# A change to a kernel

A Trainium2 kernel in raw Bass. Each change is traced through the code before it is run; then its result is given, and at the end why.

## The inputs

From the reference program:

~~~python
D_MODEL = 1024
BATCH = 1
SEQ = 1024
DEPTH = 1
GRID_W = 64
CTX_LEN = 256
H_A = 8
KV_A = 2
G_A = H_A // KV_A
DH_A = 64
WINDOW = 128
BLOCK = 128
BAND = BLOCK + 2 * WINDOW
H_B = 8
NOPE_B = 64
ROPE_B = 32
V_B = 64
Q_RANK = 384
KV_RANK = 256
MLA_SCALE = (NOPE_B + ROPE_B) ** -0.5
W_QA = H_A * DH_A
W_KA = KV_A * DH_A
W_VA = KV_A * DH_A
IN_WIDTHS = (W_QA, W_KA, W_VA, Q_RANK, KV_RANK, ROPE_B)
IN_DIM = sum(IN_WIDTHS)
SPLIT_POINTS = tuple(int(v) for v in np.cumsum(IN_WIDTHS)[:-1])
MIX_DIM = H_A * DH_A + H_B * V_B
N_EXPERTS = 16
CAP_FACTOR = 2
D_FF = 512
ROPE_BASE = 10000.0
EPS = 1e-6
CHUNK = 64
GDN_HEADS = 4
GDN_DK = 128
GDN_DV = 128
GDN_CONV = 4
ATT_HEADS = 8
ATT_DH = 64
ATT_BAND = 9
REL_CLIP = 128
D_FF_2 = 2816
FFN_CONV = 3
KEY_A = GDN_HEADS * GDN_DK
VAL_A = GDN_HEADS * GDN_DV
WIDTH_B = ATT_HEADS * ATT_DH
IN_SIZES = (KEY_A, KEY_A, VAL_A, VAL_A, GDN_HEADS, GDN_HEADS,
            WIDTH_B, WIDTH_B, WIDTH_B, D_MODEL, D_MODEL)
D_IN = sum(IN_SIZES)
def setup_inputs(seed=0):
    out = dict(first_inputs(seed))
    for name, value in second_inputs(seed + 1).items():
        if name != "x":
            out[name + "_2"] = value
    return out
def setup_inputs(seed=0):
    import zlib
    import numpy as np
    out = dict(_drawn_inputs(seed))
    spreads = {}
    factors = {'ctx': 2.696,
     'b_mod': 6.66,
     'norm_attn': 8.0,
     'norm_ffn': 6.896,
     'sink': 8.0,
     'q_norm': 8.0,
     'kv_norm': 8.0,
     'w_q_up': 2.856,
     'norm_mix_w_2': 4.714,
     'gdn_norm_w_2': 7.558,
     'norm_ffn_w_2': 13.36,
     'conv_ffn_b_2': 14.256,
     'norm_final_w_2': 7.48,
     'rel_bias_2': 3.419}
    for name, (base, spread) in spreads.items():
        noise = np.random.default_rng([zlib.crc32(name.encode()), seed]).standard_normal(out[name].shape)
        drawn = base * np.exp(spread * noise) if base else spread * noise
        out[name] = __import__('jax').numpy.asarray(drawn.astype(out[name].dtype))
    for name, factor in factors.items():
        out[name] = (out[name] * factor).astype(out[name].dtype)
    return out
~~~

## The kernel

This version passes the check below. Parts that the changes do not touch are left out, as marked.

~~~python
import numpy as np
import concourse.bass as bass
from concourse import mybir
F32 = mybir.dt.float32
BF16 = mybir.dt.bfloat16
U32 = mybir.dt.uint32
I32 = mybir.dt.int32
ALU = mybir.AluOpType
ACT = mybir.ActivationFunctionType
AX = mybir.AxisListType
P = 128
D = 1024
KD = D // P
SEQ, CTX = 1024, 256
NT, NC = SEQ // P, CTX // P
NK = NT + NC
# ... lines 17 to 48 left out
        self.ps = nc.alloc_psum_tensor("banks", [P, 8 * BANK], F32)
# ... lines 50 to 61 left out
    def area(self, name, at, *shape, dtype=F32, parts=P):
        n = int(np.prod(shape)) * (2 if dtype == BF16 else 4) // 4
        assert at + n <= self.words, (name, at, n, self.words)
        return self.nc.alloc_sbuf_tensor_at(name, [parts, *shape], dtype, offset=self.base + 4 * at)
    def bank(self, b, n=BANK):
        return self.ps[:, BANK * b:BANK * b + n]
def transpose_groups(c, name, groups, ident):
    nc = c.nc
    tp, by_act, by_dve = (c.sem(f"{name}_{x}") for x in ("transposed", "out_act", "out_dve"))
    with nc.Block(no_gpsimd_drain=True) as block:
        @block.tensor
        def _(pe):
            for i, (pieces, target, _, _) in enumerate(groups):
                if i >= 8:
                    pe.wait_ge((by_act, by_dve)[i % 2], (i - 8) // 2 + 1)
                for j, piece in enumerate(pieces):
                    m = target.shape[0]
                    last = nc.tensor.transpose(c.ps[0:m, BANK * (i % 8) + P * j:BANK * (i % 8) + P * j + P],
                                               piece, ident[:, :])
                last.then_inc(tp, 1)
        @block.scalar
        def _(act):
            for i in range(0, len(groups), 2):
                pieces, target, scale, shift = groups[i]
                act.wait_ge(tp, i + 1)
                src = c.ps[0:target.shape[0], BANK * (i % 8):BANK * (i % 8) + P * len(pieces)]
                nc.scalar.activation(target, src, ACT.Identity, scale=1.0 if scale is None else scale,
                                     bias=0.0 if shift is None else shift).then_inc(by_act, 1)
        @block.vector
        def _(dve):
            for i in range(1, len(groups), 2):
                pieces, target, scale, shift = groups[i]
                dve.wait_ge(tp, i + 1)
                src = c.ps[0:target.shape[0], BANK * (i % 8):BANK * (i % 8) + P * len(pieces)]
                if shift is not None:
                    ins = nc.vector.tensor_scalar(target, src, scale, shift, ALU.mult, ALU.add)
# ... lines 98 to 104 left out
        last = nc.tensor.matmul(out[32 * (q % 4):32 * (q % 4) + 32, :], silu[:, q, :], w[:, q, :], start=q < 4, stop=q >= 4, skip_group_check=True)
    return last
def first_rows(c, k, d, x, later_x, ring, part):
# ... lines 108 to 112 left out
    with nc.Block(no_gpsimd_drain=True) as block:
# ... lines 114 to 149 left out
        def _(pe):
# ... lines 151 to 161 left out
            for q in range(KD):
                if q == 4:
                    pe.wait_ge(scales, 1)
                for j in range(4):
                    last = nc.tensor.transpose(c.bank(q)[:, P * j:P * j + P], x[:, j, P * q:P * q + P], k.ident[:, :])
# ... lines 167 to 191 left out
def project_in(c, k, d, x, junk, slab, part):
# ... lines 193 to 195 left out
    mm, vec, copied, sq, scaled, sd, rs, link, turn = (c.sem(f"in_{s}") for s in
# ... lines 197 to 213 left out
    with nc.Block(no_gpsimd_drain=True) as block:
# ... lines 215 to 225 left out
        def _(pe):
            def turn(slot):
                for i in (2 * slot, 2 * slot + 1):
                    t0, n, q = groups[i]
                    pe.wait_ge(normed, t0 + n - 4)
                    if i >= 2:
                        pe.wait_ge((by_act, by_dve)[i % 2], i // 2)
                    for j in range(n):
                        last = nc.tensor.transpose(bank_of(i)[:, P * j:P * j + P], x[:, t0 - 4 + j, P * q:P * q + P], k.ident[:, :])
                    last.then_inc(turned, 1)
# ... lines 236 to 255 left out
            for t in range(NK):
# ... lines 257 to 262 left out
                for cut, (i, a, b) in enumerate(cuts):
# ... lines 264 to 273 left out
                    if cut < len(slots.get(t, ())):
                        turn(slots[t][cut])
# ... lines 276 to 282 left out
        def _(dve):
            step = Chain(dve, turn)
# ... lines 285 to 318 left out
            def turned_out(slot):
                i = 2 * slot + 1
                dve.wait_ge(turned, i + 1)
                scale, shift = factors(i)
                nc.vector.tensor_scalar(target(i), bank_of(i), scale, shift, ALU.mult, ALU.add).then_inc(by_dve, 1)
# ... lines 324 to 354 left out
        def _(act):
# ... lines 356 to 363 left out
            def turned_out(slot):
                i = 2 * slot
                act.wait_ge(turned, i + 1)
                scale, shift = factors(i)
                nc.scalar.activation(target(i), bank_of(i), ACT.Identity, scale=scale, bias=shift).then_inc(by_act, 1)
# ... lines 369 to 463 left out
class Pair:
    def __init__(self, q, keys, values, out, masks=(), sink=None, bias=None):
        self.q, self.keys, self.values, self.out = q, keys, values, out
        self.masks, self.sink, self.bias = masks, sink, bias
        self.tiles = len(values[0])
def attend_pairs(c, k, name, pairs, bufs, bias_in=None, before=None):
# ... lines 470 to 473 left out
    prob, probT, col, pre = bufs
# ... lines 475 to 477 left out
    for s, pair in enumerate(pairs):
        mine = []
        for i, a in enumerate(range(0, 2 * pair.tiles, 4)):
# ... lines 481 to 483 left out
            pieces.append((s, a, min(4, 2 * pair.tiles - a), e, by[e]))
        of_pair.append(mine)
    def second(u):
        return 2 * BANK if pairs[u].tiles <= 4 else 2 * BANK - P
# ... lines 488 to 490 left out
    def both(u):
        at = SET * BANK * (u % 2)
        return c.ps[:, at:at + 2 * second(u)].rearrange("p (e m) -> p e m", e=2)[:, :, 0:P * pairs[u].tiles]
# ... lines 494 to 508 left out
    def tile_of(s, i):
        pair = pairs[s]
        return prob[:, s % 3, i // pair.tiles, P * (i % pair.tiles):P * (i % pair.tiles) + P]
    with nc.Block(no_gpsimd_drain=True) as block:
# ... lines 513 to 515 left out
        def _(pe):
            def turn(s, part):
                for g in of_pair[s][part]:
                    _, a, m, _, _ = pieces[g]
                    pe.wait_ge(evened, 2 * s + 1 + (a + m - 1) // pairs[s].tiles)
                    if use_of_piece[g] >= 2:
                        pe.wait_ge(*freed[use_of_piece[g] - 2])
                    for j in range(m):
                        last = nc.tensor.transpose(turn_bank(g, P * m)[:, P * j:P * j + P], tile_of(s, a + j), k.ident[:, :])
                    last.then_inc(turned, 1)
            n_apart = 0
            for s in range(-2, n + 1):
                u = s + 2
                if u < n:
# ... lines 530 to 533 left out
                    for e, a, key in pair.keys:
                        m = key.shape[-1]
                        bank = (e * second(u) + a) // BANK
                        if pair.tiles > 4 and e == 1 and a == 0:
# ... lines 538 to 541 left out
                        if pair.tiles > 4 and e == 0 and a == BANK:
# ... lines 543 to 548 left out
                if 0 <= s < n:
                    turn(s, slice(0, 2))
                if s >= 1:
# ... lines 552 to 559 left out
                    tiles = pairs[v].tiles
                    for j in range(tiles):
                        for e in range(2):
                            last = nc.tensor.matmul(out[64 * e:64 * e + 64, :], pairs[v].values[e][j],
                                             probT[:, v % 2, P * (e * tiles + j):P * (e * tiles + j) + P],
                                             start=j == 0, stop=j == tiles - 1, skip_group_check=True)
                    last.then_inc(mixed, 1)
                if 0 <= s < n:
                    turn(s, slice(2, 3))
# ... lines 569 to 577 left out
        def _(dve):
# ... lines 579 to 586 left out
            for s in range(-2, n + 1):
                u = s + 2
                if u < n:
# ... lines 590 to 597 left out
                    else:
# ... lines 599 to 602 left out
                        m = P * pair.tiles
                        for e in range(2):
                            step.put(nc.vector.tensor_tensor_reduce(out=pre[:, u % 2, e, 0:m], in0=scores(u, e, 0, m), in1=pair.bias[e],
                                                                    scale=1.0, scalar=NEG, op0=ALU.add, op1=ALU.max,
                                                                    accum_out=st[:, 0, e:e + 1]))
                        step.wait()
                        nc.vector.tensor_scalar(st[:, 1, :], st[:, 0, :], -1.0, None, ALU.mult).then_inc(negmax, 1)
                    if u:
                        inverse(u - 1)
                if u == n:
                    inverse(n - 1)
                if s >= 1:
                    v = s - 1
                    dve.wait_ge(mixed, v + 1)
                    nc.vector.tensor_copy(pairs[v].out, product(v)).then_inc(taken, 1)
                if 0 <= s < n:
                    piece_out(dve, s, 1, nc.vector.tensor_copy, out_dve)
        @block.gpsimd
        def _(pool):
            for s, pair in enumerate(pairs):
                m = P * pair.tiles
                pool.wait_ge(inverted, s + 1)
                for e in range(2):
                    nc.gpsimd.tensor_tensor(prob[:, s % 3, e, 0:m], prob[:, s % 3, e, 0:m], col[:, s % 4, 0, e:e + 1].to_broadcast([P, m]),
                                            ALU.mult).then_inc(evened, 1)
        @block.scalar
        def _(act):
            for s in range(-2, n):
                if s >= 0:
                    piece_out(act, s, 0, lambda o, i: nc.scalar.activation(o, i, ACT.Identity), out_act)
                u = s + 2
                if u < n:
                    pair, st = pairs[u], col[:, u % 4]
                    act.wait_ge(negmax, u + 1)
                    if pair.sink is not None:
                        nc.scalar.activation(st[:, 4, :], st[:, 3, :], ACT.Exp).then_inc(sunk, 1)
                    if u >= 3:
                        act.wait_ge(turned, of_pair[u - 3][-1] + 1)
                    m = P * pair.tiles
                    for e in range(2):
                        nc.scalar.activation(prob[:, u % 3, e, 0:m], scores(u, e, 0, m) if pre is None else pre[:, u % 2, e, 0:m],
                                             ACT.Exp, bias=st[:, 1, e:e + 1], accum_out=st[:, 2, e:e + 1]).then_inc(exped, 1)
class Query:
    def __init__(self, q, keys, values, out):
        self.q, self.keys, self.values, self.out = q, keys, values, out
def attend_by_keys(c, k, name, units, bufs, before=None):
    nc = c.nc
    scored, evicted, maxed, turned, negmax, spread, shifted, exped, summed, mixed, totalled, inverted, spread_back, taken = (
        c.sem(f"{name}_{s}") for s in ("scored", "evicted", "maxed", "turned", "negmax", "spread", "shifted", "exped", "summed", "mixed",
# ... lines 652 to 662 stand in the diff
        return prob[:, u % 2, 2 * i:2 * i + 2, :]
    def product(u):
        return c.bank(6 + u % 2)
    with nc.Block(no_gpsimd_drain=True) as block:
        @block.sync
        def _(sp):
            before(sp, scored)
        @block.tensor
        def _(pe):
# ... lines 672 to 688 stand in the diff
                if u:
                    pe.wait_ge(shifted, 5 * u)
                for i in range(4):
                    last = nc.tensor.transpose(c.bank(5)[:, P * i:P * i + P], col[:, u % 2, 0, i:i + 1].to_broadcast([P, P]), k.ident[:, :])
                last.then_inc(spread, 1)
            def mix(u, j):
                pe.wait_ge(exped, 5 * u + j // 2 + 1)
                if j == 0 and u >= 2:
                    pe.wait_ge(taken, u - 1)
                for e in range(2):
                    last = nc.tensor.matmul(product(u)[64 * e:64 * e + 64, 0:QB], units[u].values[e][j], tile(u, j)[:, QB * e:QB * e + QB],
                                            start=j == 0, stop=j == NK - 1, skip_group_check=True)
                last.then_inc(mixed, 1)
            def total(u):
                pe.wait_ge(summed, 5 * u + 5)
                if u == 0:
                    pe.wait_ge(ready, 1)
                for i in range(4):
                    last = nc.tensor.matmul(product(u)[:, QB + i:QB + i + 1], acc[:, u % 2, 0, P * i:P * i + P], k.one[:, :],
                                            start=True, stop=True, skip_group_check=True)
                last.then_inc(totalled, 1)
            def spread_inverse(u):
                pe.wait_ge(inverted, u + 1)
                for j in range(2):
                    for e in range(2):
                        last = nc.tensor.matmul(product(u)[64 * e:64 * e + 64, QB + P * j:QB + P * j + P],
# ... lines 715 to 750 stand in the diff
                    dve.wait_ge(spread, u - 1)
                nc.vector.reduce_max(col[:, u % 2, 0, :], c.bank(4).rearrange("p (i m) -> p i m", i=4), AX.X, negate=True).then_inc(negmax, 1)
# ... lines 753 to 760 stand in the diff
                if u >= 2:
                    dve.wait_ge(spread_back, u - 1)
                nc.vector.reciprocal(col[:, u % 2, 1, :], product(u)[:, QB:QB + 4]).then_inc(inverted, 1)
            def take(u):
                dve.wait_ge(spread_back, u + 1)
                dve.wait_ge(mixed, NK * u + NK)
# ... lines 767 to 785 stand in the diff
                for i in range(1, 5):
                    pool.wait_ge(exped, 5 * u + i + 1)
                    if i == 1:
                        if u >= 2:
                            pool.wait_ge(totalled, u - 1)
                        nc.gpsimd.tensor_tensor(acc[:, u % 2], tiles(u, 0), tiles(u, 1), ALU.add).then_inc(summed, 1)
                    else:
                        pool.wait_ge(summed, 5 * u + i - 1)
                        nc.gpsimd.tensor_tensor(acc[:, u % 2], acc[:, u % 2], tiles(u, i), ALU.add).then_inc(summed, 1)
                pool.wait_ge(summed, 5 * u + 4)
                nc.gpsimd.tensor_tensor(acc[:, u % 2, 0, :], acc[:, u % 2, 0, :], acc[:, u % 2, 1, :], ALU.add).then_inc(summed, 1)
        @block.scalar
        def _(act):
            def evict(u, j):
                g = NK * u + j
                act.wait_ge(scored, g + 1)
                if u >= 2:
                    act.wait_ge(mixed, NK * (u - 2) + j + 1)
                    act.wait_ge(summed, 5 * (u - 2) + max(j // 2, 1))
                nc.scalar.activation(tile(u, j), score_bank(g), ACT.Identity).then_inc(evicted, 1)
# ... lines 806 to 819 stand in the diff
    F = k.F
    x_all, later_x = c.area("x_all", F, 4, D), c.area("x_later", F + 36096, 6, D)
    k.hT = c.area("hT", F + 10240, KD, SEQ)
    k.hcT = c.area("hcT", F + 18432, KD, CTX)
    k.w_in = [c.area(f"w_in{i}", F + 20480 + 4096 * i, KD, n) for i, n in enumerate((512, 512, W_IN - 1024))]
    k.junk = k.tmp
    k.w_in_in = [c.sem(f"w_in_in{i}") for i in range(3)]
    k.w_out_in = [c.kept_sem(f"w_out_in{i}") for i in range(2)]
    k.late_in = c.sem("late_constants_in")
    k.tile_in = [c.kept_sem(f"tile_in{t}") for t in range(NK)]
    k.up_in = {"q": c.sem("w_q_up_in"), "kv": c.sem("w_kv_up_in")}
    first_rows(c, k, d, x_all, later_x, c.area("wmod_ring", F + 32000, 3, KD, BANK), c.area("mod_parts", F + 44288, 4, BANK))
    k.qk_tok = c.area("qk_tok", F, NK, 640)
    k.lat_tok = c.area("lat_tok", F + 33024, NK, 640)
    k.kr_key = c.area("kr_key", F + 6400, NK, ROPE)
    k.v_a = c.area("v_a", F + 6720, NK, 128)
    k.raw = c.area("raw", F + 8000, 2, 928)
    k.lstat = c.area("lstat", F + 9856, 3, NK, 2)
    project_in(c, k, d, later_x, c.area("junk_in", F + 32000, D), c.area("wmod_slab", F + 42240, KD, BANK), c.area("mod_part", F + 46336, BANK))
    k.qT_a = c.area("qT_a", F + 10240, 4, SEQ)
    k.kT_a = c.area("kT_a", F + 14336, NK * P)
    k.cqT = c.area("cqT", F + 20480, KQ, SEQ)
    k.ckvT = c.area("ckvT", F + 23552, KKV, NK * P)
    k.w_q_up = c.area("w_q_up", F + 26112, KQ, 768)
    k.w_kv_up = c.area("w_kv_up", F + 28416, KKV, 1024)
    groups = []
    for t0 in (0, 4):
        for j in range(4):
            groups.append(([k.qk_tok[:, t, P * j:P * j + P] for t in g(t0)], k.qT_a[:, j, P * t0:P * t0 + BANK], DA ** -0.5, None))
        groups.append(([k.qk_tok[:, t, 512:640] for t in g(t0)], k.kT_a[:, CTX + P * t0:CTX + P * t0 + BANK], None, None))
        for q in range(KQ):
            groups.append(([k.lat_tok[:, t, 256 + P * q:256 + P * q + P] for t in g(t0)], k.cqT[:, q, P * t0:P * t0 + BANK],
                           k.q_norm[:, q:q + 1], None))
        for q in range(KKV):
            groups.append(([k.lat_tok[:, t, P * q:P * q + P] for t in g(t0)], k.ckvT[:, q, CTX + P * t0:CTX + P * t0 + BANK],
                           k.kv_norm[:, q:q + 1], None))
    groups.append(([k.qk_tok[:, t, 512:640] for t in (8, 9)], k.kT_a[:, 0:CTX], None, None))
    for q in range(KKV):
        groups.append(([k.lat_tok[:, t, P * q:P * q + P] for t in (8, 9)], k.ckvT[:, q, 0:CTX], k.kv_norm[:, q:q + 1], None))
    transpose_groups(c, "turn_in", groups, k.ident)
    k.OT = c.area("OT", F + 38832, KD, SEQ)
    bufs = (c.area("prob", F + 30464, 3, 2, 5 * P), c.area("probT", F + 34304, 2, 10 * P), c.area("softmax_columns", F + 36864, 4, 5, 2), None)
    def up_weights(sp):
        sp.dma_start(k.w_q_up[:, :, :], d["w_q_up"]).then_inc(k.up_in["q"], 16)
        sp.dma_start(k.w_kv_up[:, :, :], d["w_kv_up"]).then_inc(k.up_in["kv"], 16)
    pairs = []
    for j in range(4):
        for qt in range(NT):
            lo, hi = max(qt - 1, 0), min(qt + 1, NT - 1)
            band = [k.kT_a[64 * e:64 * e + 64, CTX + P * lo:CTX + P * (hi + 1)] for e in range(2)]
            ctx = [k.kT_a[64 * e:64 * e + 64, 0:CTX] for e in range(2)]
            m = P * (hi - lo + 1)
            if m == 3 * P:
                keys = [(0, 2 * BANK // 2, band[0][:, 2 * P:3 * P]), (1, CTX, band[1]), (0, 0, ctx[0]), (1, P, ctx[1][:, P:CTX]),
                        (0, CTX, band[0][:, 0:2 * P]), (1, 0, ctx[1][:, 0:P])]
            else:
                keys = [(0, 0, ctx[0]), (1, 0, ctx[1]), (0, CTX, band[0]), (1, CTX, band[1])]
            masks = []
            for e in range(2):
                if lo < qt:
                    masks.append((e, CTX, k.mask_prev[:, :]))
                if hi > qt:
                    masks.append((e, CTX + P * (hi - lo), k.mask_next[:, :]))
            tiles = [0, 1] + [NC + t for t in range(lo, hi + 1)]
            pairs.append(Pair([k.qT_a[64 * e:64 * e + 64, j, P * qt:P * qt + P] for e in range(2)], keys,
                              [[k.v_a[:, t, 64 * e:64 * e + 64] for t in tiles] for e in range(2)],
                              k.OT[:, j, P * qt:P * qt + P], masks,
                              k.sink[:, :].rearrange("p (e j) -> p j e", e=2)[:, j, :]))
    attend_pairs(c, k, "window", pairs, bufs, before=up_weights)
    k.b_tok = c.area("b_tok", F + 6720, NK, HB, QKB)
    k.qT_b = c.area("qT_b", F + 30464, HB, SEQ, parts=QKB)
    project_up(c, k, d, "q")
    groups = [([k.b_tok[:, t, h, :] for t in g(t0)], k.qT_b[:, h, P * t0:P * t0 + BANK], QKB ** -0.5, None)
              for t0 in (0, 4) for h in range(HB)]
    transpose_groups(c, "turn_qb", groups, k.ident)
    k.v_b = c.area("v_b", F + 14400, NK, 512)
    project_up(c, k, d, "kv")
    k.kT_b = c.area("kT_b", F + 19520, HB, NK * P, parts=QKB)
    groups = [([k.b_tok[:, t, h, :] for t in ts], k.kT_b[:, h, P * ts[0]:P * ts[0] + P * len(ts)], None, None)
# ... lines 899 to 905 stand in the diff
                   k.OT[:, 4 + i, 2 * P * qb:2 * P * qb + 2 * P]) for i in range(HB // 2) for qb in range(NT // 2)]
    k.w_out = [c.area("w_out0", F + 19520, KD, BANK), c.area("w_out1", F + 5120, KD, BANK)]
    def out_weights(sp, scored):
        sp.wait_ge(scored, NK * len(units) // 2)
        sp.dma_start(k.w_out[0][:, :, :], d["w_out"][0]).then_inc(k.w_out_in[0], 16)
    attend_by_keys(c, k, "latent", units, bufs, before=out_weights)
def mix_and_route(c, k, d):
    nc = c.nc
    product, gated, summed, squared, rooted, inverted, normed, turned, h_by_act, h_by_dve, logits = (
        c.sem(f"mix_{s}") for s in ("product", "gated", "summed", "squared", "rooted", "inverted", "normed", "turned", "h_by_act", "h_by_dve",
                                    "logits"))
    shifted, exped, soft, lists, ranked, listed, link = (
        c.sem(f"route_{s}") for s in ("shifted", "exped", "soft", "lists", "ranked", "listed", "link"))
    xn_out, y_out, router_in = [c.sem(f"xn_out{i}") for i in range(4)], c.sem("x1_out"), c.sem("router_in")
    x1, xn, h2T, junk, stat = k.x1, k.xn, k.h2T, k.junk, k.stat
    aff, affT, vals, idxs, idxf, rev, cols, sel = k.route
    wg, wu, wd = k.expert_w
    rated, rows_out = c.sem("route_rated"), c.sem("route_rows_out")
    slab_in, slab_summed, slab_out, gate_made, gate_out = (c.sem(f"gate_f_{s}") for s in ("slab_in", "summed", "copied", "made", "out"))
    NR = CAP // 8
    def rated_rows(t):
        return c.bank(7 - t // 4)[:, BANK // 2 + P * (t % 2):BANK // 2 + P * (t % 2) + P]
    with nc.Block(no_gpsimd_drain=True) as block:
        @block.sync
        def _(sp):
            for t in range(NT):
                sp.dma_start(x1[:, t, :], d["x"][0, P * t:P * t + P, :]).then_inc(k.tile_in[t], 16)
            sp.dma_start(k.w_out[1][:, :, :], d["w_out"][1]).then_inc(k.w_out_in[1], 16)
            sp.dma_start(k.w_router[:, :, :], d["w_router"]).then_inc(router_in, 16)
            sp.dma_start(k.pick16[:, :], d["pick16"]).then_inc(router_in, 16)
            sp.dma_start(wg[0][:, :, :], d["w_gate"][0]).then_inc(k.wg_in[0], 16)
            sp.dma_start(wu[0][:, :, :], d["w_up"][0]).then_inc(k.wg_in[0], 16)
            sp.dma_start(wd[0][:, :, :], d["w_down"][0]).then_inc(k.wd_in[0], 16)
            sp.wait_ge(product, NT)
            sp.dma_start(k.gate_slab[0][:, :, :], d["w_mod"][10]).then_inc(slab_in, 16)
            for t in range(NT):
                sp.wait_ge(normed, t + 1)
                sp.dma_start(k.xn_dram[P * t:P * t + P, :], xn[:, t % 4, :]).then_inc(xn_out[t % 4], 16)
                sp.dma_start(k.y_dram[P * t:P * t + P, :], x1[:, t, :]).then_inc(y_out, 16)
            sp.wait_ge(product, 2 * NT)
            sp.dma_start(k.gate_slab[1][:, :, :], d["w_mod"][11]).then_inc(slab_in, 16)
            sp.dma_start(wg[1][:, :, :], d["w_gate"][1]).then_inc(k.wg_in[1], 16)
            sp.dma_start(wu[1][:, :, :], d["w_up"][1]).then_inc(k.wg_in[1], 16)
            sp.wait_ge(slab_summed, 1)
            sp.dma_start(wd[1][:, :, :], d["w_down"][1]).then_inc(k.wd_in[1], 16)
            sp.wait_ge(slab_summed, 2)
            sp.wait_ge(y_out, 16 * NT)
            sp.dma_start(wg[2][:, :, :], d["w_gate"][2]).then_inc(k.wg_in[2], 16)
            sp.dma_start(wu[2][:, :, :], d["w_up"][2]).then_inc(k.wg_in[2], 16)
# ... lines 955 to 958 left out
        def _(pe):
            def mix(half, t):
                i = NT * half + t
                if i >= 4:
                    pe.wait_ge(gated, i - 3)
                for q in range(KD):
                    last = nc.tensor.matmul(c.bank(i % 4), k.OT[:, q, P * t:P * t + P], k.w_out[half][:, q, :], start=q == 0, stop=q == KD - 1)
                last.then_inc(product, 1)
            def turn(t):
                pe.wait_ge(normed, t + 1)
                if t:
                    pe.wait_ge(h_by_act, t)
                    pe.wait_ge(h_by_dve, t)
                for q in range(KD):
                    last = nc.tensor.transpose(c.ps[:, 4 * BANK + P * q:4 * BANK + P * q + P], xn[:, t % 4, P * q:P * q + P], k.ident[:, :])
                last.then_inc(turned, 1)
# ... lines 975 to 990 left out
            for t in range(NT):
                mix(0, t)
            pe.wait_ge(k.w_out_in[1], 16)
            pe.wait_ge(router_in, 32)
            for t in range(NT + 3):
                if t < NT:
                    mix(1, t)
                if 0 <= t - 3 < NT:
                    pick(t - 3)
                if 0 <= t - 1 < NT:
                    turn(t - 1)
# ... lines 1002 to 1004 left out
            for j in range(4):
                last = nc.tensor.transpose(c.ps[0:32 + NE, 6 * BANK + P * j:6 * BANK + P * j + P], aff[:, j, :], k.ident[:, :])
# ... lines 1007 to 1012 left out
            for i in range(2):
                pe.wait_ge(slab_out, i + 1)
                nc.tensor.matmul(c.bank(2 + i), k.ident[:, :], k.gate_f[:, BANK * i:BANK * i + BANK], start=True, stop=False)
                nc.tensor.matmul(c.bank(2 + i), k.pick_all[:, :], k.gate_part[i][:, :], start=False, stop=True).then_inc(gate_made, 1)
            pe.wait_ge(ranked, 1)
            for i, (at, src) in enumerate(((0, vals), (0, idxf), (32, rev[0]), (32, rev[1]))):
                last = nc.tensor.transpose(c.bank(i // 2)[:, NE * (i % 2):NE * (i % 2) + NE], src[at:at + NE, :], k.ident[at:at + NE, at:at + NE])
                last.then_inc(listed, 1)
        @block.scalar
        def _(act):
# ... lines 1023 to 1030 left out
            def exponents(b):
                act.wait_ge(shifted, b + 1)
                a = aff[:, :, 32 * b:32 * b + NE]
                nc.scalar.activation(a, a, ACT.Exp).then_inc(exped, 1)
# ... lines 1035 to 1039 left out
            for t in range(NT + 1):
# ... lines 1041 to 1051 left out
                if t == 6:
                    exponents(0)
# ... lines 1054 to 1056 left out
            exponents(1)
# ... lines 1058 to 1064 left out
        def _(dve):
            step = Chain(dve, link)
            def mixed(half, t):
                i = NT * half + t
                at = slice(BANK * half, BANK * half + BANK)
                tmp = k.tmp[:, BANK * (i % 2):BANK * (i % 2) + BANK]
                if half == 0:
# ... lines 1072 to 1127 left out
            for r in range(NR):
                top = vals[:, 8 * r:8 * r + 8]
                step(nc.vector.max(top, affT[:, :]))
                step.put(nc.vector.max_index(idxs[:, 8 * r:8 * r + 8], top, affT[:, :]))
                if r < NR - 1:
                    step(nc.vector.match_replace(affT[:, :], top, affT[:, :], -1.0))
# ... lines 1134 to 1147 left out
def experts(c, k, d):
# ... lines 1149 to 1154 left out
    with nc.Block(no_gpsimd_drain=True) as block:
# ... lines 1156 to 1183 left out
        def _(pe):
            def turn_x(e):
# ... lines 1186 to 1189 left out
                for q in range(KD):
                    last = nc.tensor.transpose(c.ps[:, P * q:P * q + P], x[:, e % 4, P * q:P * q + P], k.ident[:, :])
# ... lines 1192 to 1202 left out
            def turn_h(e):
                pe.wait_ge(s["gated"], e + 1)
                for f in range(KF):
                    last = nc.tensor.transpose(c.ps[:, 4 * BANK + P * f:4 * BANK + P * f + P], h[:, P * f:P * f + P], k.ident[:, :])
                last.then_inc(s["h_turned"], 1)
            def down(e):
# ... lines 1209 to 1212 left out
                for half in range(2):
                    for f in range(KF):
                        last = nc.tensor.matmul(c.bank(5 + half), hT[:, f, :], wd[e % 3][:, f, BANK * half:BANK * half + BANK],
# ... lines 1216 to 1249 left out
        def _(dve):
# ... lines 1251 to 1258 left out
            def result(e):
# ... lines 1260 to 1262 left out
                for half in range(2):
                    at = slice(BANK * half, BANK * half + BANK)
                    nc.vector.scalar_tensor_tensor(y[e % 2][:, at], c.bank(5 + half), k.valT[:, e:e + 1], k.gate_f[:, at],
# ... lines 1266 to 1277 left out
def between_blocks(c, k, d, loads, x, xw, junk, stat, hT, w_z, w_ba, ring, ring_in):
# ... lines 1279 to 1283 left out
    with nc.Block(no_gpsimd_drain=True) as block:
# ... lines 1285 to 1371 left out
        def _(pe):
            for g in range(NT // 2):
# ... lines 1374 to 1377 left out
                for q in range(KD):
                    for j in range(2):
                        last = nc.tensor.transpose(turned_at(g, q)[:, P * j:P * j + P], xw[:, 2 * g + j, P * q:P * q + P], k.ident[:, :])
                last.then_inc(turned, 1)
def first_experts(c, k, d):
    nc, F = c.nc, k.F
# ... lines 1384 to 1418 left out
class Filler:
# ... lines 1420 to 1431 left out
    def multiply(self, pe, key):
        nc = self.c.nc
        while self.n < self.points[key]:
            f, half, q = self.n // 16, self.n // 8 % 2, self.n % 8
            u = self.n // 8
            if q == 0:
                if half == 0:
# ... lines 1439 to 1441 left out
            last = nc.tensor.matmul(self.c.bank(6 + half), self.ring[:, f % 2, q, :], self.hT[:, q, BANK * half:BANK * half + BANK],
# ... lines 1443 to 1446 left out
    def copy_out(self, act, key):
        nc = self.c.nc
        while 8 * (self.out + 1) <= self.points[key]:
            u = self.out
            f, half = u // 2, u % 2
            if f >= self.kept:
                to = self.qkT[:, f, BANK * half:BANK * half + BANK]
            else:
                to = self.stage[f % 2][:, BANK * half:BANK * half + BANK]
                if half == 0 and f >= 2:
                    act.wait_ge(self.stored[f % 2], 16 * (f // 2))
            act.wait_ge(self.product, u + 1)
            nc.scalar.activation(to, self.c.bank(6 + half), ACT.Identity, scale=self.k.qb_scale[:, f:f + 1]).then_inc(self.copied, 1)
# ... lines 1460 to 1467 left out
def delta_gate_rows(c, k, d, hT, w_z, w_ba, ba_rows, z, w_v, T, T3):
# ... lines 1469 to 1472 left out
    with nc.Block(no_gpsimd_drain=True) as block:
# ... lines 1474 to 1481 left out
        def _(pe):
            pe.wait_ge(k.w_z_in, 32)
            for t in range(NT):
# ... lines 1485 to 1489 left out
                if t == 1:
                    for half in range(2):
                        for q in range(KD):
                            g = 32 * (q % 4)
                            last = nc.tensor.matmul(c.bank(4 + half)[g:g + 32, :], w_ba[:, q, :], hT[:, q, BANK * half:BANK * half + BANK],
# ... lines 1495 to 1545 left out
        last = 2 * P * (NT * h + NT - 1) + CHUNK
# ... lines 1547 to 1691 left out
def delta_tokens(c, k, d, hT, w_v, v, qv, kT, v_tile, kd, kbg, vb, rows, fill):
    nc = c.nc
    rows_link = c.sem("first_rows_link")
    linear, exped, logged, gated, sums, exponents, scaled = (c.sem(f"gates_{s}") for s in ("linear", "exp", "log", "gate", "sums", "exponents",
# ... lines 1696 to 1704 left out
    with nc.Block(no_gpsimd_drain=True) as block:
# ... lines 1706 to 1714 left out
        def _(pe):
            def turn(t):
                if t >= 2:
                    pe.wait_ge(used, 3 * (t - 1))
                for h in range(GH):
                    nc.tensor.transpose(c.bank(2 + 2 * (t % 2))[:, P * h:P * h + P], kT[:, h, P * t:P * t + P], k.ident[:, :])
                for h in range(GH):
                    i = 2 * P * (NT * h + t) - CHUNK
                    x = flat[:, i:i + P] if i > 0 else v_tile[:, :]
                    last = nc.tensor.transpose(c.bank(3 + 2 * (t % 2))[:, P * h:P * h + P], x, k.ident[:, :])
                last.then_inc(turned, 1)
            for t in range(NT):
# ... lines 1727 to 1731 left out
                if t == 1:
# ... lines 1733 to 1736 left out
                    turn(0)
                elif t >= 2:
                    turn(t - 1)
            turn(NT - 1)
        @block.gpsimd
        def _(pool):
            step = Chain(pool, rows_link)
            pool.wait_ge(exponents, 1)
# ... lines 1745 to 1747 left out
        def _(act):
# ... lines 1749 to 1765 left out
            act.wait_ge(exponents, 1)
# ... lines 1767 to 1771 left out
        def _(dve):
# ... lines 1773 to 1795 left out
            dve.sem_inc(exponents, 1)
# ... lines 1797 to 1819 left out
    def bank(t, b, n=W):
        return c.bank(3 * (t % 2) + b, n)
# ... lines 1822 to 2046 left out
def gated_norm(c, k, o, z, tmp, cols, oaT, loads, fill):
# ... lines 2048 to 2051 left out
    with nc.Block(no_gpsimd_drain=True) as block:
# ... lines 2053 to 2076 left out
        def _(pe):
            for t in range(NT):
                fill.multiply(pe, ("gnorm", t))
            for t in range(NT):
# ... lines 2081 to 2083 left out
                for h in range(GH):
                    last = nc.tensor.transpose(c.bank(t % 4)[:, P * h:P * h + P], o[:, t, h, :], k.ident[:, :])
# ... lines 2086 to 2098 left out
def mix_branches(c, k, d, hT, aT, bT, big, small, S, T, Ta, Tb, part, pr, sig, w_o, x, slot, xn, norm_row, stat, junk, hT3, ffn_w0):
# ... lines 2100 to 2144 left out
    with nc.Block(no_gpsimd_drain=True) as block:
# ... lines 2146 to 2192 left out
        def _(pe):
            def turn(t):
                pe.wait_ge(normed, t + 1)
                if t:
                    pe.wait_ge(by_act, t)
                    pe.wait_ge(by_dve, t)
                for q in range(KD):
                    last = nc.tensor.transpose(c.ps[:, 4 * BANK + P * q:4 * BANK + P * q + P], xn[:, t % 4, P * q:P * q + P], k.ident[:, :])
                last.then_inc(turned, 1)
# ... lines 2202 to 2224 left out
            for i in range(2 * NT):
                half, t = i // NT, i % NT
                if t == 0:
                    pe.wait_ge(w_o_in[half], 16)
# ... lines 2229 to 2233 left out
                for q in range(KD):
                    if i == 0:
                        pe.wait_ge(mixed, q + 1)
                    last = nc.tensor.matmul(c.bank(i % 4), sig[:, q, P * t:P * t + P], w_o[half][:, q, :], start=q == 0, stop=q == KD - 1)
                last.then_inc(product_o, 1)
                if i >= NT + 1:
                    turn(t - 1)
            turn(NT - 1)
# ... lines 2242 to 2271 left out
        def _(dve):
# ... lines 2273 to 2338 left out
            for i in range(2 * NT):
                half, t = i // NT, i % NT
                cols = slice(H * half, H * half + H)
                if half == 0:
# ... lines 2343 to 2345 left out
                if half:
# ... lines 2347 to 2646 left out
def second_block(c, k, d, out):
# ... lines 2648 to 2678 left out
    M = A + 8192
    g4 = lambda t: list(range(t, t + 4))
    top = c.words - NT * D
# ... lines 2682 to 2684 left out
    between_blocks(c, k, d, loads, c.area("x2", top, NT, D), c.area("x2_weighed", top - NT * D, NT, D),
# ... lines 2686 to 2725 left out
    bufs = (c.area("band_prob", M + 8192, 3, 2, 5 * P), c.area("band_probT", M + 21504, 2, 10 * P), c.area("band_cols", M + 24064, 4, 5, 2),
# ... lines 2727 to 2747 left out
    attend_pairs(c, k, "band", pairs, bufs, bias_in=h_in[1], before=gate_weights)
# ... lines 2749 to 2805 left out
def constants(c, k, d):
# ... lines 2807 to 2818 left out
    k.ident, k.ident_bf = loaded("ident", P), loaded("ident_bf", P, dtype=BF16, late=True)
# ... lines 2820 to 2836 left out
    k.F = at[0]
# ... lines 2838 to 2872 left out
def layout(i):
# ... lines 2874 to 2886 left out
    x["ident"] = np.eye(P, dtype=np.float32)
# ... lines 2888 to 2920 left out
~~~

## The check

Each version is built for the chip and then run in the instruction-level simulator with its race detector on. The run must end, and the outputs must be finite and agree with the reference within bounds. A version can fail by a data race, a semaphore race, a deadlock, NaN or inf, wrong values, a read of memory that it has not written, or a refusal by the build. The simulator fills memory that was never written with NaN and refuses most reads of bytes that still belong to an earlier tile.

## Change 1, to the kernel above

~~~diff
--- before.py
+++ after.py
@@ -652,11 +652,11 @@
                                        "totalled", "inverted", "spread_back", "taken"))
     ready, taken_one = c.sem(f"{name}_ones_set"), c.sem(f"{name}_inverse_out")
     prob, acc, top, col = bufs
-    n, QB, LAG = len(units), 2 * P, 14
-    END = NK * n + LAG + 5
-    half = lambda x: x.rearrange("p (e m) -> p e m", e=2)
+    n, QB = len(units), 2 * P
     def score_bank(g):
         return c.bank(g % 4)
+    def highest_upto(g):
+        return (NK - 1) * (g // NK) + g % NK
     def tile(u, j):
         return prob[:, u % 2, j, :]
     def tiles(u, i):
@@ -672,17 +672,20 @@
             def score(u, j):
                 g = NK * u + j
                 if g >= 4:
-                    pe.wait_ge(evicted, g - 3)
+                    if (g - 4) % NK == 0:
+                        pe.wait_ge(evicted, g - 3)
+                    else:
+                        pe.wait_ge(maxed, highest_upto(g - 4))
                 for e in range(2):
                     last = nc.tensor.matmul(score_bank(g)[:, QB * e:QB * e + QB], units[u].keys[e][:, P * j:P * j + P], units[u].q[e],
                                             start=True, stop=True, skip_group_check=True)
                 last.then_inc(scored, 1)
             def turn(u):
-                pe.wait_ge(maxed, 5 * u + 5)
+                pe.wait_ge(maxed, (NK - 1) * (u + 1))
                 if u:
                     pe.wait_ge(negmax, u)
                 for i in range(4):
-                    last = nc.tensor.transpose(c.bank(4)[:, P * i:P * i + P], top[:, 0, P * i:P * i + P], k.ident[:, :])
+                    last = nc.tensor.transpose(c.bank(4)[:, P * i:P * i + P], top[:, P * i:P * i + P], k.ident[:, :])
                 last.then_inc(turned, 1)
             def spread_max(u):
                 pe.wait_ge(negmax, u + 1)
@@ -715,36 +718,39 @@
                                                 col[:, u % 2, 1, 2 * e + j:2 * e + j + 1].to_broadcast([P, 64]), k.ident[:, :],
                                                 start=True, stop=True, skip_group_check=True)
                 last.then_inc(spread_back, 1)
-            for g in range(END):
-                u, j = divmod(g, NK)
-                if u < n:
-                    score(u, j)
-                if j == 0 and 1 <= u <= n:
-                    turn(u - 1)
-                if j == 1 and 1 <= u <= n:
-                    spread_max(u - 1)
-                if 0 <= g - LAG < NK * n:
-                    mix(*divmod(g - LAG, NK))
-                v, i = divmod(g - LAG - NK, NK)
-                if i == 1 and 0 <= v < n:
-                    total(v)
-                if i == 3 and 0 <= v < n:
-                    spread_inverse(v)
+            for u in range(n + 2):
+                for j in range(NK):
+                    if u < n:
+                        score(u, j)
+                    if j == 1 and 1 <= u <= n:
+                        turn(u - 1)
+                    if j == 2:
+                        if u >= 2:
+                            for i in range(NK // 2, NK):
+                                mix(u - 2, i)
+                        if 1 <= u <= n:
+                            spread_max(u - 1)
+                    if j == 6 and u >= 2:
+                        total(u - 2)
+                    if j == 7:
+                        if u >= 2:
+                            spread_inverse(u - 2)
+                        if 1 <= u <= n:
+                            for i in range(NK // 2):
+                                mix(u - 1, i)
         @block.vector
         def _(dve):
             nc.vector.memset(k.one[:, :], 1.0).then_inc(ready, 1)
-            def highest(u, i):
-                dve.wait_ge(evicted, NK * u + 2 * i + 2)
-                if i == 1:
+            def highest(u, j):
+                g = NK * u + j
+                dve.wait_ge(evicted, g + 1)
+                if j == 1:
                     if u:
                         dve.wait_ge(turned, u)
-                    nc.vector.tensor_tensor(top[:, :, :], tiles(u, 0), tiles(u, 1), ALU.max).then_inc(maxed, 1)
+                    nc.vector.tensor_tensor(top[:, :], score_bank(g), tile(u, 0), ALU.max).then_inc(maxed, 1)
                 else:
-                    dve.wait_ge(maxed, 5 * u + i - 1)
-                    nc.vector.tensor_tensor(top[:, :, :], top[:, :, :], tiles(u, i), ALU.max).then_inc(maxed, 1)
-                if i == 4:
-                    dve.wait_ge(maxed, 5 * u + 4)
-                    nc.vector.tensor_tensor(top[:, 0, :], top[:, 0, :], top[:, 1, :], ALU.max).then_inc(maxed, 1)
+                    dve.wait_ge(maxed, highest_upto(g - 1))
+                    nc.vector.tensor_tensor(top[:, :], score_bank(g), top[:, :], ALU.max).then_inc(maxed, 1)
             def highest_of(u):
                 dve.wait_ge(turned, u + 1)
                 if u >= 2:
@@ -753,8 +759,8 @@
             def shift(u, i):
                 if i == 0:
                     dve.wait_ge(spread, u + 1)
-                if i < 2:
-                    dve.wait_ge(maxed, 5 * u + 1)
+                if i == 0:
+                    dve.wait_ge(maxed, highest_upto(NK * u + 1))
                 nc.vector.tensor_tensor(tiles(u, i), tiles(u, i), c.bank(5).unsqueeze(1).to_broadcast([P, 2, 2 * QB]), ALU.add).then_inc(shifted, 1)
             def invert(u):
                 dve.wait_ge(totalled, u + 1)
@@ -767,19 +773,20 @@
                 nc.vector.tensor_copy(k.inverse[:, :], product(u)[:, QB:2 * QB]).then_inc(taken_one, 1)
                 dve.wait_ge(taken_one, u + 1)
                 nc.vector.tensor_tensor(units[u].out, product(u)[:, 0:QB], k.inverse[:, :], ALU.mult).then_inc(taken, 1)
-            for g in range(END):
-                u, j = divmod(g, NK)
-                if j == 0 and 1 <= u <= n:
-                    highest_of(u - 1)
-                if 1 <= u <= n and j % 2:
-                    shift(u - 1, j // 2)
-                if u < n and j % 2 and j > 1:
-                    highest(u, j // 2)
-                v, i = divmod(g - LAG - NK, NK)
-                if i == 2 and 0 <= v < n:
-                    invert(v)
-                if i == 4 and 0 <= v < n:
-                    take(v)
+            for u in range(n + 2):
+                for j in range(NK):
+                    if j == 1 and 1 <= u <= n:
+                        highest_of(u - 1)
+                    if j and j % 2 == 0 and 1 <= u <= n:
+                        shift(u - 1, j // 2 - 1)
+                    if j == 9 and 1 <= u <= n:
+                        shift(u - 1, 4)
+                    if u < n and j:
+                        highest(u, j)
+                    if j == 6 and u >= 2:
+                        invert(u - 2)
+                    if j == 8 and u >= 2:
+                        take(u - 2)
         @block.gpsimd
         def _(pool):
             for u in range(n):
@@ -806,14 +813,14 @@
             def exponents(u, i):
                 act.wait_ge(shifted, 5 * u + i + 1)
                 nc.scalar.activation(tiles(u, i), tiles(u, i), ACT.Exp).then_inc(exped, 1)
-            for g in range(END):
-                u, j = divmod(g, NK)
-                if u < n:
-                    evict(u, j)
-                if j % 2 == 0:
-                    v, i = (u - 1, j // 2 - 1) if j else (u - 2, 4)
-                    if 0 <= v < n:
-                        exponents(v, i)
+            for u in range(n + 2):
+                for j in range(NK):
+                    if u < n:
+                        evict(u, j)
+                    if j == 0 and u >= 2:
+                        exponents(u - 2, 4)
+                    if j >= 3 and j % 2 and 1 <= u <= n:
+                        exponents(u - 1, j // 2 - 1)
 def first_attention(c, k, d, upto=99):
     nc = c.nc
     g = lambda t: list(range(t, t + 4))
@@ -899,7 +906,7 @@
               for ts in ([0, 1, 2, 3], [4, 5, 6, 7], [8, 9]) for h in range(HB)]
     transpose_groups(c, "turn_kb", groups, k.ident)
     k.one, k.inverse = c.area("one", F, 1), c.area("inverse", F + 64, 2 * P)
-    bufs = (c.area("prob_b", F + 320, 2, NK, 4 * P), c.area("prob_sums", F + 10560, 2, 2, 4 * P), c.area("highest", F + 12608, 2, 4 * P),
+    bufs = (c.area("prob_b", F + 320, 2, NK, 4 * P), c.area("prob_sums", F + 10560, 2, 2, 4 * P), c.area("highest", F + 12608, 4 * P),
             c.area("softmax_columns_b", F + 8, 2, 2, 4))
     units = [Query([k.qT_b[:, 2 * i + e, 2 * P * qb:2 * P * qb + 2 * P] for e in range(2)], [k.kT_b[:, 2 * i + e, :] for e in range(2)],
                    [[k.v_b[:, t, 64 * (2 * i + e):64 * (2 * i + e) + 64] for t in range(NK)] for e in range(2)],
~~~

### Trace

1. Hunks in order.
- Setup: `LAG`, `END` and `half` go. `highest_upto(g)` = 9*(g//10) + g%10 is added.
- PE: `score` waits on `maxed` or `evicted`; `turn` waits `maxed` 9(u+1) and reads `top[:, P*i:...]`; a new issue loop over u and j replaces the one over g.
- DVE: `highest(u, j)` reads `score_bank(g)` (banks 0-3) per tile, and `top` is [P, 512]; the `shift` wait is kept only for i == 0; new issue loop.
- ACT: new issue loop around `evict` and `exponents`.
- `bufs`: "highest" shrinks from 1024 to 512 words.

2. Removed names. `half`, `LAG` and `END` were used only in lines the diff removes; no printed line of the function still uses them. The smaller area starts at the same F+12608, so it needs no new room.

3. Do the `maxed` counts match? `highest(u, j)` runs for j = 1..9 and increments once each, so after (u, j) the count is 9u + j. `highest_upto(10u+j)` gives the same: g=13 gives 12, g=9 gives 9. `turn(u)` waits 9(u+1), all nine of the unit. Only DVE increments `maxed`, so no other increment can meet these waits.

4. Can PE overwrite a score bank still being read? Bank g%4 is rewritten by g+4. For g-4 = 5, `score` waits `maxed` >= 5, which is `highest(0,5)`. That instruction waited `evicted` >= 6, so ACT's read is finished too. For g-4 = 10 (j=0), DVE never reads the bank: `highest(1,1)` takes `tile(u, 0)` from SBUF, and PE waits `evicted` >= 11. The bank is free in both cases.

5. Do ACT and DVE read one bank at once? The Trainium skill's PSUM page makes even two reads on one bank × quadrant a collision. `dve.wait_ge(evicted, g + 1)` stands before the DVE read, and `evicted` is attached to the ACT read itself. The two reads are ordered. Other DVE reads are in banks 4 to 7, while ACT reads only 0-3.

6. Operands of `highest`: one fp32 PSUM input [P,512] and one fp32 SBUF input, output in SBUF. That is one PSUM tensor, as the same skill page requires, and everything starts at partition 0. `tile(u,0)` is written by `evict(u,0)`; the wait `evicted` >= 10u+2 covers it. For j=2, `top` comes from j=1, awaited through `maxed` >= 9u+1.

7. `top` reuse. `highest(1,1)` overwrites `top` after `turned` >= 1, i.e. after all four transposes of `turn(0)`, which waited `maxed` >= 9. Old readers and writers are done. The columns still run 256e + query, so the maxima and `reduce_max` over bank 4 mean the same as before.

8. `shift`. Does losing the wait at i=1 hurt? DVE now reads only tile 0 of `prob` for maxima, and `shift(u,0)` covers that with `maxed` >= 9u+1. The ACT writes of all ten tiles are covered by the chain `spread` u+1, `negmax`, `turned`, `maxed` 9(u+1), `evicted`. The shift order is i=0..3 at j=2,4,6,8 and i=4 at j=9, so `shifted` 5u+i+1 still names the right tile pair.

9. Deadlock, first trips. u=0: scores 0-3 go freely; score 4 needs `evicted` 1; score 5 needs `maxed` 1; all advance. u=1: score 10 needs `maxed` 6, score 11 needs 7, then `turn(0)` needs 9; DVE has no block before `highest(0,9)`. DVE j=1: `highest_of(0)` needs `turned` 1, given. PE score 12 needs `maxed` 8, then `spread_max(0)` needs `negmax` 1. DVE j=2 `shift(0,0)` follows. ACT after `evict(1,3)` runs `exponents(0,0)`. PE at j=7: score 17 needs `maxed` 12, then `mix(0,0..4)` needs `exped` 3. ACT gives it after `evict(1,7)`, whose score precedes the mixes; `shift(0,2)` sits on DVE before `highest(1,6)`. No cycle.

10. Middle trip u=2. `evict(2,0)` needs `mixed` 1 and `summed` 1; mixes 0-4 were issued at u=1. Then `exponents(0,4)` needs `shifted` 5, given at DVE u=1, j=9. PE issues scores 20 to 22, with `turn(1)` between, then `mix(0,5..9)` needing `exped` 5: available. `evict(2,5)` needs `mixed` 6, now met. PE `total(0)` after score 26 (`maxed` 20) needs `summed` 5 from Pool, reached once `exped` is 5. DVE j=6 passes `highest(2,6)` (`evicted` 27, hence score 26, before `total`) and then `invert(0)`. PE `spread_inverse(0)` gets `inverted` 1, then `mix(1,0..4)` needs `exped` 8, i.e. `shift(1,2)`, already issued before `invert(0)`. `highest(2,8)` needs score 28, issued after those mixes; `take(0)` follows with `spread_back` 1 and `mixed` 10. It closes.

11. Last trips, n = 16. u=16: no scores; `turn(15)`, `mix(14,5..9)`, `spread_max(15)`, `total(14)`, `spread_inverse(14)`, `mix(15,0..4)`. u=17: `exponents(15,4)` at j=0, `mix(15,5..9)`, `total(15)`, `invert(15)`, `spread_inverse(15)`, `take(15)`. Every unit is completed once; `take` runs 16 times.

12. Accumulation bits in banks 6 and 7. A `start=True` from `total(u)` into the mix's bank would clear the bits under partial sums, and the next mix would then overwrite them instead of adding. For one unit the order is mix 0-4, mix 5-9 (next u, j=2), `total` (j=6), `spread_inverse` (j=7); the other unit's mixes use the other bank. `mix(2,0)` at u=3 returns to bank 6 after `taken` 1. `total` starts only after `mix(u,9)` in PE order, so no sum is lost.

13. `k.inverse`: `spread_inverse(v)` now precedes `mix(v+1,0)`, which waits `taken` v. Is the write in `take(v)` still behind the read in `take(v-1)`? For v+2 < n, `highest(v+2,8)` precedes `take(v)` on DVE and needs score (v+2,8), issued after that `taken` wait. At u=16, `highest_of(15)` waits through `turned` on `maxed` 144 from `highest(15,9)`, issued after `take(13)`. At u=17, `totalled` 16 descends from `shifted` 80, issued after `take(14)`. VectorE's queue is strict FIFO per the PSUM page, so these later increments stand behind the reads. The old tail had the same form for its last unit.

14. `evict` reuse of `prob`: besides `shift` and `exponents`, which work in place ahead of mix, readers of `tile(u-2, j)` are mix, Pool's sums and DVE's first maximum. The `mixed` and `summed` waits cover the first two; the third precedes `shift`, `exped` and `mixed`. `out_weights` still waits `scored` 80, after the eight units of heads 0-3, and that count is unchanged.

15. Weighing. No fault found. The riskiest new access is the DVE read of `score_bank(g)`, closed by `dve.wait_ge(evicted, g + 1)` on one side and `pe.wait_ge(maxed, highest_upto(g - 4))` on the other. The remaining doubt is the tail ordering of `k.inverse`, which leans on in-order DVE completion. The forecast is a pass.

Verdict before the run: it passes the check (chance of passing: 90 in 100).

### Result

The version passed the check. It also gave the right result on a Trainium2 chip.

## Why change 1 passed

A near version failed with a data race:

~~~text
PsumBankConflict: PSUM bank conflict (core 0): Activation READ(banks) and the earlier PE WRITE(banks) both use PSUM bank 0, partitions 0-31, and nothing orders them: the earlier instruction is PE instruction #1642 and engine Activation is only synchronized with PE instructions through #1634.
Prior Instruction I-4222 :  PE Matmult out=[dt.float32@banks_set+256:[[4096, 128], [1, 256]]] in=[dt.float32@qT_b_3607_set+1024:[[8192, 96], [1, 256]], dt.float32@kT_b_4028_set+1792:[[10240, 96], [1, 128]]] start_tensor_calc=True stop_tensor_calc=True tile_size=(128, 128) tile_position=(0, 0)  update:S[latent_scored]++1
[cut]
~~~

From that version to this one:

~~~diff
--- before.py
+++ after.py
@@ -673,5 +673,8 @@
                 g = NK * u + j
                 if g >= 4:
-                    pe.wait_ge(maxed, highest_upto(g - 4))
+                    if (g - 4) % NK == 0:
+                        pe.wait_ge(evicted, g - 3)
+                    else:
+                        pe.wait_ge(maxed, highest_upto(g - 4))
                 for e in range(2):
                     last = nc.tensor.matmul(score_bank(g)[:, QB * e:QB * e + QB], units[u].keys[e][:, P * j:P * j + P], units[u].q[e],
~~~

It could most easily have broken where `score` refills a bank. Change 1 gives banks 0 to 3 a second reader: `highest` now reads `score_bank(g)` after ACT's `evict` has. For tiles j = 1 to 9, waiting `maxed` at `highest_upto(g - 4)` covers both readers, because `highest` first does `dve.wait_ge(evicted, g + 1)`.

Tile j = 0 has no `highest`; its copy is read from `tile(u, 0)`. There `highest_upto(10u)` is 9u, already reached by the previous unit's last maximum (for u = 0 it is 0, met from the start), so it says nothing about `evict(u, 0)`. The branch `if (g - 4) % NK == 0:` with `pe.wait_ge(evicted, g - 3)` covers that case.

The near version lacked the branch. Its printed matmult uses q offset 1024 (head 1, query 0) and key offset 1792 = 1280 + 512 (head 1, tile 4): unit 0, g = 4, e = 1, bank 0. Its wait was `maxed` >= 0. #1634 lies eight instructions, or four two-matmul scores, before #1642, which fits score 0, the only one `evict(0, 0)` awaits. The unnamed reader is likely that evict.

The deciding rule, from the PSUM skill page and the message: two engines on one bank × quadrant must be ordered.

The trace in hindsight. The forecast was right. Step 4 decided it: it treats j = 0 apart, sees that "DVE never reads the bank" for g-4 = 10, and closes it with `evicted` >= 11, the same wait whose absence, at g-4 = 0, made the near version fail. Step 5 closes the other pair, ACT against DVE reading one bank. Recounted: score 17 needs `maxed` 12, score 26 needs 20, `mix(1,4)` needs `exped` 8, and eight of sixteen units give `scored` 80. Step 15's doubt about `k.inverse` was met by no report in the simulator, and the chip run gave the right result; that one run does not prove the order on every schedule.

To carry over. When a buffer gains a second reader and its refill wait moves to that reader's semaphore, check each index the new reader skips: there the count may already be met, and the first reader needs its own wait unless another wait already covers it.
